# A change to a kernel

A Trainium2 kernel in raw Bass. Each change is traced through the code before it is run; then its result is given, and at the end why.

## The inputs

From the reference program:

~~~python
D_MODEL = 1024
BATCH = 1
SEQ = 256
DEPTH = 2
DEC_BATCH = 8
DEC_SEQ = 4
PAST_LEN = 2048
PAGE_SIZE = 128
SSD_HEAD_DIM = 64
SSD_INNER = D_MODEL
SSD_HEADS = SSD_INNER // SSD_HEAD_DIM
SSD_GROUPS = 2
SSD_HPG = SSD_HEADS // SSD_GROUPS
SSD_STATE = 128
SSD_CONV = 4
SSD_CHUNK = 128
SSD_CONV_DIM = SSD_INNER + 2 * SSD_GROUPS * SSD_STATE
SSD_IN = SSD_INNER + SSD_CONV_DIM + SSD_HEADS
RWKV_HEAD_DIM = 64
RWKV_DIM = D_MODEL
RWKV_HEADS = RWKV_DIM // RWKV_HEAD_DIM
RWKV_DECAY_LORA = 64
RWKV_A_LORA = 64
RWKV_GATE_LORA = 128
RWKV_IN = 3 * RWKV_DIM + RWKV_DECAY_LORA + RWKV_A_LORA + RWKV_GATE_LORA
RWKV_LN_EPS = 64e-5
MLA_HEADS = 8
MLA_NOPE = 128
MLA_ROPE = 64
MLA_QK = MLA_NOPE + MLA_ROPE
MLA_V = 128
MLA_Q_RANK = 512
MLA_KV_RANK = 256
MLA_IN = MLA_Q_RANK + MLA_KV_RANK + MLA_ROPE
MLA_OUT = MLA_HEADS * MLA_V
ROPE_BASE = 10000.0
Q_BLOCK = 128
IN_DIM = SSD_IN + RWKV_IN + MLA_IN
N_BRANCH = 3
D_FF = 2816
FFN_CONV = 3
NORM_EPS = 1e-6
~~~

The reference program's inputs, by name, type and shape:

~~~text
x_prompt: float32 [1, 256, 1024]
x_sample: float32 [8, 4, 1024]
cache_kv_latent: float32 [2, 160, 128, 256]
cache_k_rope: float32 [2, 160, 128, 64]
page_table: int32 [8, 16]
state_ssm: float32 [2, 8, 16, 64, 128]
state_ssm_conv: float32 [2, 8, 3, 1536]
state_rwkv: float32 [2, 8, 16, 64, 64]
state_rwkv_shift: float32 [2, 8, 3328]
state_ffn_conv: float32 [2, 8, 2, 5632]
norm_mix_g: float32 [2, 1024]
w_in: float32 [2, 1024, 6736]
ssd_conv_w: float32 [2, 4, 1536]
ssd_conv_b: float32 [2, 1536]
ssd_dt_bias: float32 [2, 16]
ssd_a_log: float32 [2, 16]
ssd_d: float32 [2, 16]
ssd_norm_g: float32 [2, 1024]
rwkv_shift_mu: float32 [2, 3328]
rwkv_w0: float32 [2, 1024]
rwkv_w_up: float32 [2, 64, 1024]
rwkv_a0: float32 [2, 1024]
rwkv_a_up: float32 [2, 64, 1024]
rwkv_g_up: float32 [2, 128, 1024]
rwkv_k_k: float32 [2, 1024]
rwkv_k_a: float32 [2, 1024]
rwkv_r_k: float32 [2, 16, 64]
rwkv_ln_g: float32 [2, 1024]
rwkv_ln_b: float32 [2, 1024]
mla_q_a_g: float32 [2, 512]
mla_w_q_b: float32 [2, 512, 8, 192]
mla_kv_a_g: float32 [2, 256]
mla_w_kb: float32 [2, 256, 8, 128]
mla_w_vb: float32 [2, 256, 8, 128]
mla_q_norm_g: float32 [2, 192]
mla_k_norm_g: float32 [2, 192]
w_gate: float32 [2, 1024, 3072]
b_gate: float32 [2, 3072]
w_o_ssd: float32 [2, 1024, 1024]
w_o_rwkv: float32 [2, 1024, 1024]
w_o_mla: float32 [2, 1024, 1024]
w_out: float32 [2, 1024, 1024]
norm_ffn_g: float32 [2, 1024]
ffn_w_up: float32 [2, 1024, 5632]
ffn_conv_w: float32 [2, 3, 5632]
ffn_conv_b: float32 [2, 5632]
ffn_w_down: float32 [2, 2816, 1024]
~~~

## The kernel

This version passes the check below. Parts that the changes do not touch are left out, as marked.

~~~python
from contextlib import ExitStack
import numpy as np
import concourse.bass as bass
from concourse import mybir
F32 = mybir.dt.float32
I32 = mybir.dt.int32
F32R = mybir.dt.float32r
ALU = mybir.AluOpType
ACT = mybir.ActivationFunctionType
AX = mybir.AxisListType
ds = bass.ds
P = 128
# ... lines 13 to 16 left out
NB = 8
NS = 4
NSAM = NB * NS
T = SEQ + NSAM
TOK = [(0, 128), (128, 128), (SEQ, NSAM)]
PAGES = 16
NPOOL = 160
# ... lines 24 to 29 left out
HEADS, NOPE, ROPE, QRANK, KVRANK = 8, 128, 64, 512, 256
# ... lines 31 to 40 left out
BANK = 512
# ... lines 42 to 69 left out
        at, n = CCOL[name]
# ... lines 71 to 95 left out
    for n, (first, rows) in enumerate(TOK):
# ... lines 97 to 120 left out
    def __init__(self, eng, sem, base=0):
        self.eng, self.sem, self.base, self.n = eng, sem, base, 0
# ... lines 123 to 126 left out
class Kit:
    def __init__(self, nc, dram):
        self.nc, self.d = nc, dram
    def col(self, name, j=0, n=None, rows=P):
        at, width = CCOL[name]
        return self.const[0:rows, at + j:at + (width if n is None else j + n)]
    def par(self, name, j=0, n=1):
        at, width = PCOL[name]
        return self.params[:, at + j:at + j + n]
    def ldram(self, name):
        a = self.d[name]
        names = "abcdefg"[:len(a.shape) - 1]
        s = a[ds(self.layer, 1)]
        sp = " ".join(names)
        first = f"(l {names[0]})" if names else "l"
        return s.rearrange(f"l {sp} -> {first} {' '.join(names[1:])}")
class Stage:
# ... lines 144 to 152 left out
    def sem(self, name):
        s = self.nc.alloc_semaphore(name + self.tag)
        self.sems.append(s)
        return s
    def sb(self, name, shape, dt=F32):
        return self.ctx.enter_context(self.nc.sbuf_tensor(name + self.tag, shape, dt))
    def ps(self, name, shape, dt=F32):
        return self.ctx.enter_context(self.nc.psum_tensor(name + self.tag, shape, dt))
# ... lines 161 to 176 left out
def bc(ap, n):
    return ap.unsqueeze(len(ap.shape)).to_broadcast(list(ap.shape) + [n])
def load_x(nc, k):
    with Stage(nc) as st:
# ... lines 181 to 192 stand in the diff
                for d in range(DT):
                    for n, (first, rows) in enumerate(TOK):
                        last = nc.tensor.transpose(banks[:, d, first:first + rows],
                                                   x_tm[0:rows, n, d * P:(d + 1) * P], k.col("ident", 0, rows, rows))
                    last.then_inc(transposed, 1)
            @block.vector
            def _(dve):
                for d in range(DT):
                    dve.wait_ge(transposed, d + 1)
                    nc.vector.tensor_copy(k.xT[:, d, :], banks[:, d, 0:T]).then_inc(copied, 1)
def load_unit(sp, k, ring, loaded, split, w, first_col, width, turn, slot, first):
    if not first:
        sp.wait_ge(split, (turn - 1) * RING + slot + 1)
    at = (turn * RING + slot) * width + first_col
    sp.dma_start(ring[:, slot, :].rearrange("p (t n) -> p t n", n=width),
                 w[:, ds(at, width)].rearrange("(t p) n -> p t n", p=P)).then_inc(loaded[slot], 16)
def round_unit(nc, act, ring, heads, loaded, multiplied, rounded, turn, slot, first, per=16, tiles=DT * 2):
    act.wait_ge(loaded[slot], (turn + 1) * per)
    if not first:
        act.wait_ge(multiplied, (turn - 1) * RING + (slot + 1))
    nc.scalar.copy(heads[:, slot, 0:tiles * P], ring[:, slot, 0:tiles * P]).then_inc(rounded, 1)
def rest_unit(ops, eng, ring, heads, rests, rounded, split, turn, slot, tiles=DT * 2):
    eng.wait_ge(rounded, turn * RING + (slot + 1))
    ops.tensor_tensor(rests[:, slot, 0:tiles * P], ring[:, slot, 0:tiles * P],
                            heads[:, slot, 0:tiles * P].bitcast(F32), ALU.subtract).then_inc(split, 1)
# ... lines 218 to 221 left out
def ahead(turn, slot):
# ... lines 223 to 228 stand in the diff
        ring = st.sb("mla_w", [P, 4, DT, 256])
# ... lines 230 to 232 left out
        kpeT = ring[0:ROPE, 2, :, :].rearrange("p t n -> p (t n)")[:, 0:T]
        spent = sq[:, :, :].rearrange("p a b -> p (a b)")
        lat_tm = spent[:, 0:3 * KVRANK].rearrange("p (n r) -> p n r", n=3)
        rot = spent[:, 3 * KVRANK:3 * KVRANK + 384].rearrange("p (n j c) -> p n j c", n=3, j=4)
# ... lines 237 to 250 left out
        turned, lat_kept, step = st.sem("transposed"), st.sem("latent_rows_ready"), st.sem("dve_step")
        rotated, back, back_kept, stored = st.sem("rotated"), st.sem("kpe_turned_back"), st.sem("kpe_T_ready"), st.sem("stored")
        with st.block() as block:
            @block.sync
            def _(sp):
                for q in range(4):
                    sp.dma_start(ring[:, 0, 2 * q:2 * q + 2, :],
                                 w[2 * q * P:2 * (q + 1) * P, OFF_MLA:OFF_MLA + 256].rearrange("(t p) n -> p t n", p=P)).then_inc(piece_in[q], 16)
                for i in range(1, 3):
                    sp.dma_start(ring[:, i, :, :], w[:, OFF_MLA + 256 * i:OFF_MLA + 256 * (i + 1)].rearrange("(t p) n -> p t n", p=P)).then_inc(loaded[i], 16)
                sp.wait_ge(y_summed, 2)
                for j in range(2):
                    sp.dma_start(ring[:, 3, :, j * ROPE:(j + 1) * ROPE], w[:, OFF_MLA + 768:OFF_MLA + 832].rearrange("(t p) n -> p t n", p=P)).then_inc(loaded[3], 16)
                for buf, name in ((k.w_kb, "mla_w_kb"), (k.w_vb, "mla_w_vb")):
                    sp.dma_start(buf[:, :, :], k.ldram(name).rearrange("(t p) h e -> p t (h e)", p=P)).then_inc(kv_in, 16)
                sp.wait_ge(kv_in, 32)
                sp.wait_ge(lat_kept, 2)
                sp.dma_start(k.ldram("p_kv_latent").rearrange("o (n p) r -> p (o n) r", p=P), lat_tm[:, 0:2, :]).then_inc(stored, 16)
                sp.dma_start(k.ldram("s_kv_latent").rearrange("b t r -> (b t) r"), lat_tm[0:NSAM, 2, :]).then_inc(stored, 16)
                sp.wait_ge(rotated, 3)
                sp.dma_start(k.ldram("p_k_rope").rearrange("o (n p) r -> p (o n) r", p=P), k.kpe_tm[:, 0:2, :]).then_inc(stored, 16)
                sp.dma_start(k.ldram("s_k_rope").rearrange("b t r -> (b t) r"), k.kpe_tm[0:NSAM, 2, :]).then_inc(stored, 16)
                sp.wait_ge(stored, 64)
# ... lines 274 to 315 left out
                    last = nc.tensor.transpose(banks[0:rows, 2, n * ROPE:(n + 1) * ROPE], kpeT[:, first:first + rows], k.col("ident", 0, ROPE, ROPE))
# ... lines 317 to 325 left out
                    last = nc.tensor.transpose(banks[0:ROPE, 5, first:first + rows], k.kpe_tm[0:rows, n, :], k.col("ident", 0, rows, rows))
# ... lines 327 to 370 left out
            def _(dve):
# ... lines 372 to 390 left out
                def split_piece(q):
                    t = slice(2 * q, 2 * q + 2)
                    dve.wait_ge(piece_rounded, q + 1)
                    nc.vector.tensor_tensor(rests[:, 0, t, :], ring[:, 0, t, :], heads[:, 0, t, :].bitcast(F32), ALU.subtract).then_inc(piece_split, 1)
                for n in range(2):
                    c(nc.vector.tensor_reduce(mean[:, n, :], by_head(k.y_rows, n), AX.X, ALU.add))
                    c(nc.vector.tensor_scalar(mean[:, n, :], mean[:, n, :], 1.0 / 64, None, ALU.mult))
                    nc.vector.tensor_tensor(by_head(y, n), by_head(k.y_rows, n), bc(mean[:, n, :], 64), ALU.subtract).then_inc(centred, 1)
# ... lines 399 to 427 left out
def mla_qkv(nc, k):
    with Stage(nc) as st:
# ... lines 430 to 434 left out
        gain = st.sb("qk_gain", [P, QK])
# ... lines 436 to 441 stand in the diff
        def groups(n):
# ... lines 443 to 445 left out
        with st.block() as block:
# ... lines 447 to 452 stand in the diff
                    first, rows = TOK[n]
# ... lines 454 to 473 left out
                def turns(n):
                    rows, g0 = rows_of(n), 8 * n
                    pe.wait_ge(normed, n + 1)
                    for g, (what, part, half) in enumerate(groups(n)):
                        if g0 + g >= 2:
                            pe.wait_ge(t_kept, g0 + g - 1)
# ... lines 480 to 569 left out
def mla_prompt(nc, k):
    with Stage(nc) as st:
        s = st.sb("scores", [P, 2, 384])
        pT = st.sb("probs_T", [P, 2, 384])
        top, den = st.sb("score_max", [P, 2, 2]), st.sb("prob_sum", [P, 2, 2])
# ... lines 575 to 580 stand in the diff
        normed, turned, t_kept, out, o_kept, step = (st.sem(n) for n in ("probs_normed", "probs_turned", "probs_T_ready", "head_made", "head_kept", "dve_step"))
        spans = ((0, 128), (128, 384))
# ... lines 583 to 593 stand in the diff
                    b = h % 2
                    if h >= 2:
                        pe.wait_ge(masked, h - 1)
                    for qt, (a, z) in enumerate(spans):
                        o = banks[:, b, a:z]
                        qs = slice(qt * P, (qt + 1) * P)
                        nc.tensor.matmul(o, k.qnT[:, h, qs], k.knT[:, h, 0:z - a], start=True, stop=False, skip_group_check=True)
                        last = nc.tensor.matmul(o, k.qrT[:, h, qs], k.krT[:, h, 0:z - a], start=False, stop=True, skip_group_check=True)
                    last.then_inc(scored, 1)
# ... lines 603 to 607 left out
                            last = nc.tensor.transpose(banks[0:NSAM, 6 + g % 2, i * P:(i + 1) * P], k.samT[:, g // 2, 4 * (g % 2) + i, :], k.col("ident"))
                        last.then_inc(row_turned, 1)
                def turn(h):
                    b = h % 2
                    pe.wait_ge(normed, h + 1)
                    if h >= 2:
                        pe.wait_ge(t_kept, h - 1)
                    for j in range(3):
                        last = nc.tensor.transpose(banks[:, 2 + b, j * P:(j + 1) * P], s[:, b, j * P:(j + 1) * P], k.col("ident"))
                    last.then_inc(turned, 1)
                def values(h):
                    b = h % 2
                    pe.wait_ge(t_kept, h + 1)
# ... lines 621 to 660 left out
            def _(dve):
                c = Chain(dve, step)
                causal = k.col("causal", 0, P)
                def peaks(h):
                    b = h % 2
                    dve.wait_ge(scored, h + 1)
# ... lines 667 to 692 left out
def mla_absorb(nc, k):
    with Stage(nc) as st:
        kbT = st.sb("w_kb_T", [P, HEADS, KVRANK])
        sq = st.sb("new_key_sq", [NSAM, HEADS * NOPE])
        sqp = st.sb("new_rope_sq", [NSAM, ROPE])
        ss, ssp = st.sb("new_key_sumsq", [NSAM, HEADS]), st.sb("new_rope_sumsq", [NSAM, 1])
        mask = st.sb("new_mask", [NSAM, NSAM])
# ... lines 700 to 711 stand in the diff
                    for half in range(2):
                        for i in range(4):
                            last = nc.tensor.transpose(banks[:, 2 * r + half, i * P:(i + 1) * P],
                                                       k.w_kb[:, r, (4 * half + i) * P:(4 * half + i + 1) * P], k.col("ident"))
# ... lines 716 to 721 left out
                pe.wait_ge(t_kept, 4)
# ... lines 723 to 734 left out
            def _(act):
                for r in range(2):
                    for half in range(2):
                        act.wait_ge(turned, 2 * r + half + 1)
                        nc.scalar.copy(kbT[:, 4 * half:4 * half + 4, r * P:(r + 1) * P],
                                       banks[:, 2 * r + half, :].rearrange("p (i n) -> p i n", n=P)).then_inc(t_kept, 1)
                act.wait_ge(new_made, 1)
                nc.scalar.activation(sq[:, :], banks[0:NSAM, 5:7, :], ACT.Square).then_inc(squared, 1)
                nc.scalar.activation(sqp[:, :], k.kpe_tm[0:NSAM, 2, :], ACT.Square, accum_out=ssp[:, :]).then_inc(squared, 1)
                act.wait_ge(summed, 1)
                nc.scalar.activation(ss[:, :], ss[:, :], ACT.Ln, bias=k.col("eps", rows=NSAM), scale=1.0 / QK).then_inc(inverse, 1)
                act.wait_ge(inverse, 1)
                nc.scalar.activation(ss[:, :], ss[:, :], ACT.Exp, scale=-0.5).then_inc(inverse, 1)
# ... lines 748 to 793 left out
        rows = slice(v0, v0 + VQ)
        S, tmp = k.state[:, rows, :], k.state_tmp[:, :, :]
# ... lines 796 to 806 left out
def cache_attention(nc, k):
# ... lines 808 to 812 left out
    LW = KVRANK + 1
    ROPE_AT = (10, 13)
    Q_AT = 8
    NEW = 0
# ... lines 817 to 826 stand in the diff
        sums = st.sb("latent_sums", [P, LW])
        fold = st.sb("fold_groups", [P, 32])
        free = k.w_kb[:, :, :].rearrange("p a b -> p (a b)")
        def reuse(first, *shape):
            n = int(np.prod(shape))
            letters = "abc"[:len(shape)]
            spaced = " ".join(letters)
            return free[:, first:first + n].rearrange(f"p ({spaced}) -> p {spaced}", **dict(zip(letters, shape)))
        s = reuse(0, 2, J, 32)
        ss = reuse(1088, 2, PAGES, HEADS)
        kpT = reuse(1344, 2, P)
        top, inv, diag = (reuse(1600 + 32 * n, 1, 32)[:, 0, :] for n in range(3))
        diag = diag[0:32, :]
        kpe_sq = k.samT[:, 0:2, :, :].rearrange("p a b c -> p (a b c)").rearrange("p (j c) -> p j c", c=ROPE)
        sq = st.sb("key_sq", [P, 2, KW + 32])
        ssp = st.sb("rope_sumsq", [P, PAGES])
# ... lines 843 to 851 stand in the diff
            "page_turned", "page_head_ready", "page_T_ready", "page_keys_made", "page_scored", "page_squared", "page_summed", "page_scores_kept"))
        rope_sq, rope_sum, tot, inverse = (st.sem(n) for n in ("rope_squared", "rope_summed", "sumsq_total", "inverse_root"))
        scaled, topped, top_turned, peaked, spread, shifted, exped = (st.sem(n) for n in (
            "scores_scaled", "page_max_ready", "max_turned", "max_diag_ready", "max_spread", "scores_shifted", "exp_ready"))
        outed, sums_kept, folded, divided, vmade, step, ready = (st.sem(n) for n in (
# ... lines 857 to 864 left out
        def is_first(b):
            return isinstance(b, int) and b == 0
        def is_last(b):
            return isinstance(b, int) and b == LAST
        def query_cols(slot):
            return slice(0, 32) if slot == 0 else slice(32 + KW, WQ)
        def first_key(slot):
            return 32 if slot == 0 else 0
        def score_place(x, slot):
            return (3 * x, 0) if slot == 0 else (3 * x + 2, KB - 32)
# ... lines 875 to 900 stand in the diff
                                 k.state[b:P:NB, :, :].rearrange("p v k -> p (v k)")).then_inc(rwkv_out, 16)
                sp.wait_ge(rwkv_out, 16 * NB)
            @block.gpsimd
            def _(pool):
                pool.wait_ge(rows_back, 16 * (1 + NB))
# ... lines 906 to 933 stand in the diff
                        for n in range(3):
                            cols = slice(at + n * KB, at + (n + 1) * KB)
                            for r in range(2):
                                for m, (c, w) in enumerate(((ch, wh), (ch, wl), (cl, wh))):
                                    last = nc.tensor.matmul(kbank[:, 3 * x + n, 0:KB], c[:, x, r * P:(r + 1) * P], w[:, r, cols],
                                                            start=r == 0 and m == 0, stop=r == 1 and m == 2, skip_group_check=True)
                        last.then_inc(keyed, 1)
                        bank, o = score_place(x, slot)
                        nc.tensor.matmul(kbank[:, bank, o:o + 32], kpT[:, j // 2 % 2, :], k.qr[:, x, ds(b, 1), :].rearrange("p o c -> p (o c)"),
                                         start=False, stop=True, skip_group_check=True).then_inc(scored, 1)
                        if not is_first(b):
                            finish(b - 1, 1 - slot, j)
                def finish(b, slot, at):
                    if at == TURN_TOP:
                        pe.wait_ge(topped, b + 1)
                        nc.tensor.transpose(mbank[0:32, 0:128], top[:, :], k.col("ident")).then_inc(top_turned, 1)
# ... lines 950 to 952 left out
                                         start=True, stop=True, skip_group_check=True).then_inc(spread, 1)
# ... lines 954 to 959 stand in the diff
                            last = nc.tensor.matmul(mbank[32 * g:32 * g + 32, 0:LW], s[:, slot, j, :], c, start=j < 4, stop=j + 4 >= J,
                                                    skip_group_check=True)
                        last.then_inc(outed, 1)
                    if at == FOLD:
                        pe.wait_ge(sums_kept, b + 1)
                        for r in range(2):
                            nc.tensor.matmul(mbank[:, 320 + r * 32:320 + (r + 1) * 32], sums[:, r * P:(r + 1) * P], fold[:, :],
# ... lines 967 to 973 stand in the diff
                pe.wait_ge(divided, NB)
# ... lines 975 to 980 left out
            def _(act):
                nc.scalar.copy(wh[:, :, 32:32 + KW], k.w_kb[:, :, :]).then_inc(w_heads, 1)
                def query(b, slot):
                    nc.scalar.copy(wh[:, :, query_cols(slot)], k.qa[:, :, ds(b, 1), :].rearrange("p r o c -> p r (o c)")).then_inc(q_headed, 1)
# ... lines 985 to 987 left out
                def head(b, j):
                    x = j % 2
# ... lines 990 to 999 stand in the diff
                        x = j % 2
                        if j + 2 < PAGES:
                            head(b, j + 2)
                        elif not is_last(b):
                            head(b + 1, j + 2 - PAGES)
                        act.wait_ge(scored, base + (j + 1))
# ... lines 1006 to 1020 stand in the diff
                    if at == LN:
# ... lines 1022 to 1026 left out
                    if at == NEW:
                        nc.scalar.copy(s[:, slot, PAGES, :], k.new_scores[:, ds(b, 1), :].rearrange("p o c -> p (o c)")).then_inc(new_kept, 1)
                    if at == TURN_TOP:
                        act.wait_ge(peak_ready, b + 1)
                        nc.scalar.activation(diag[:, :], k.col("ident", 0, 32, 32), ACT.Copy, scale=peak[:, 0:1]).then_inc(peaked, 1)
# ... lines 1032 to 1038 left out
            def _(dve):
                nc.vector.memset(lat[:, :, :, KVRANK:LW], 1.0).then_inc(ready, 1)
                nc.vector.memset(new_c1[:, KVRANK:LW], 1.0).then_inc(ready, 1)
                nc.vector.tensor_copy(new_c1[:, 0:KVRANK], k.new_c[:, :]).then_inc(ready, 1)
                nc.vector.tensor_reduce(fold[:, :], k.col("ident").rearrange("p (g c) -> p c g", g=4), AX.X, ALU.add).then_inc(ready, 1)
                dve.wait_ge(w_heads, 1)
                nc.vector.tensor_tensor(wl[:, :, 32:32 + KW], k.w_kb[:, :, :], wh[:, :, 32:32 + KW].bitcast(F32), ALU.subtract).then_inc(w_split, 1)
                def query_rest(b, slot):
                    dve.wait_ge(q_headed, b + 1)
                    cols = query_cols(slot)
                    nc.vector.tensor_tensor(wl[:, :, cols], k.qa[:, :, ds(b, 1), :].rearrange("p r o c -> p r (o c)"),
                                            wh[:, :, cols].bitcast(F32), ALU.subtract).then_inc(q_split, 1)
# ... lines 1051 to 1060 stand in the diff
                        x = j % 2
                        if j + 2 < PAGES:
# ... lines 1063 to 1071 stand in the diff
                            query_rest(b + 1, 1 - slot)
                        if j - 1 in ROPE_AT:
                            half = ROPE_AT.index(j - 1)
                            dve.wait_ge(rope_sq, b * 2 + (half + 1))
                            nc.vector.tensor_reduce(ssp[:, 8 * half:8 * half + 8], kpe_sq[:, :, :], AX.X, ALU.add).then_inc(rope_sum, 1)
                        if not is_first(b):
                            finish(b - 1, 1 - slot, j)
                def finish(b, slot, at):
                    if at == TOTAL:
                        dve.wait_ge(summed, b * PAGES + PAGES)
                        dve.wait_ge(rope_sum, b * 2 + 2)
                        nc.vector.tensor_tensor(ss[:, slot, :, :], ss[:, slot, :, :], bc(ssp[:, :], HEADS), ALU.add).then_inc(tot, 1)
                    if at == SCALE:
                        dve.wait_ge(inverse, b * 2 + 2)
                        dve.wait_ge(taken, b * PAGES + PAGES)
# ... lines 1087 to 1095 left out
                    if at == SPREAD:
                        dve.wait_ge(spread, b + 1)
                        nc.vector.tensor_tensor(s[:, slot, :, :], s[:, slot, :, :], mbank[:, 288:320].unsqueeze(1).to_broadcast([P, J, 32]), ALU.subtract).then_inc(shifted, 1)
                    if at == KEEP:
                        dve.wait_ge(outed, b * GROUPS + GROUPS)
                        nc.vector.tensor_copy(sums[:, :], mbank[:, 0:LW]).then_inc(sums_kept, 1)
                    if at == DIVIDE:
                        dve.wait_ge(folded, b + 1)
                        nc.vector.reciprocal(inv[:, :], mbank[:, 384:416]).then_inc(step, 1)
# ... lines 1105 to 1112 stand in the diff
def ssd_project(nc, k):
# ... lines 1114 to 1117 left out
    w = k.ldram("w_in")
# ... lines 1119 to 1124 left out
        rows = st.sb("conv_last_rows", [3 + 3 * NB, SSD_CONV_DIM])
# ... lines 1126 to 1139 left out
        turned, rows_kept, stored, dt_made = (st.sem(n) for n in ("rows_turned", "rows_kept", "rows_stored", "dt_made"))
# ... lines 1141 to 1186 left out
                            last = nc.tensor.transpose(banks[:, 7, t * NSAM:(t + 1) * NSAM], sam_rows[:, t * P:(t + 1) * P], k.col("ident", 0, NSAM, NSAM))
# ... lines 1188 to 1191 left out
                    last = nc.tensor.transpose(banks[0:27, 2 + t // 4, t % 4 * P:(t % 4 + 1) * P], last_T[:, t, :], k.col("ident"))
# ... lines 1193 to 1299 left out
def merge(nc, k):
# ... lines 1301 to 1303 left out
    with Stage(nc) as st:
# ... lines 1305 to 1319 left out
        with st.block() as block:
            @block.sync
            def _(sp):
                for u in range(NU):
                    r = u % RING
                    if u >= RING:
                        sp.wait_ge(split, u - RING + 1)
                    for g in range(2):
                        if u < N:
                            br, d = u // DT, u % DT
                            src = wg[:, gate_tile(u) * P:(gate_tile(u) + 1) * P] if g == 0 else k.ldram(branches[br][0])[:, d * P:(d + 1) * P]
                        else:
                            d = 2 * (u - N) + g
                            src = k.ldram("w_out")[:, d * P:(d + 1) * P]
                        sp.dma_start(ring[:, r, g * DT * P:(g + 1) * DT * P].rearrange("p (t n) -> p t n", n=P),
                                     src.rearrange("(t p) n -> p t n", p=P)).then_inc(loaded[r], 16)
# ... lines 1336 to 1398 left out
            def _(dve):
# ... lines 1400 to 1414 left out
                for u in range(N):
# ... lines 1416 to 1424 left out
                    ps = banks[:, 2 * (u % 4) + 1, 0:T]
# ... lines 1426 to 1438 left out
def ffn(nc, k):
# ... lines 1440 to 1442 left out
    with Stage(nc) as st:
# ... lines 1444 to 1453 left out
        rows = st.sb("conv_last_rows", [2 + 2 * NB, 3, BANK])
# ... lines 1455 to 1458 left out
        step, kept, turned, rows_kept = (st.sem(n) for n in ("dve_step", "pads_zero", "rows_turned", "rows_kept"))
        stored = [st.sem(f"rows_stored{r}") for r in range(3)]
        added = st.sem("x_added")
        squared, summed, inverse, scaled, headed, rested = (st.sem(n) for n in (
# ... lines 1463 to 1473 left out
            def _(sp):
                def unit(i, r, first):
                    if not first:
                        sp.wait_ge(split, (i - 1) * RING + r + 1)
                    for g in range(2):
                        sp.dma_start(ring[:, r, g * DT * P:(g + 1) * DT * P].rearrange("p (t n) -> p t n", n=P),
                                     wu[:, ds((i * RING + r) * P + g * D_FF, P)].rearrange("(t p) n -> p t n", p=P)).then_inc(loaded[r], 16)
                rounds(sp, FT, RING, unit)
                for u in range(FT, FT + ND):
                    r, (d, half) = u % RING, down(u)
                    sp.wait_ge(split, u - RING + 1)
                    for q, (t0, t1) in enumerate(((0, 6), (6, HT))):
                        sp.dma_start(ring[:, r, t0 * P:t1 * P].rearrange("p (t n) -> p t n", n=P),
                                     k.ldram("ffn_w_down")[(half * HT + t0) * P:(half * HT + t1) * P, d * P:(d + 1) * P].rearrange(
                                         "(t p) n -> p t n", p=P)).then_inc(loaded[r], 16)
# ... lines 1489 to 1522 left out
                            last = nc.tensor.transpose(banks[0:18, q % 6, i * P:(i + 1) * P], last_T[:, 4 * q + i, :], k.col("ident"))
# ... lines 1524 to 1653 left out
        turned, kept, stored = st.sem("x_turned"), st.sem("x_rows_ready"), st.sem("x_stored")
        with st.block() as block:
            @block.tensor
            def _(pe):
                for n, (first, rows) in enumerate(TOK):
                    for d in range(DT):
                        last = nc.tensor.transpose(banks[0:rows, 2 * n + d // 4, d % 4 * P:(d % 4 + 1) * P], k.xT[:, d, first:first + rows], k.col("ident"))
                    last.then_inc(turned, 1)
            @block.vector
            def _(dve):
                for n, (first, rows) in enumerate(TOK):
                    dve.wait_ge(turned, n + 1)
                    nc.vector.tensor_copy(x_tm[0:rows, n, :], banks[0:rows, 2 * n:2 * n + 2, :].rearrange("p a n -> p (a n)")).then_inc(kept, 1)
            @block.sync
            def _(sp):
                sp.wait_ge(kept, 3)
                sp.dma_start(k.d["y_prompt"].rearrange("o (n p) d -> p (o n) d", p=P), x_tm[:, 0:2, :]).then_inc(stored, 16)
                sp.dma_start(k.d["y_sample"].rearrange("b t d -> (b t) d"), x_tm[0:NSAM, 2, :]).then_inc(stored, 16)
                sp.wait_ge(stored, 32)
# ... lines 1673 to 1678 left out
        last = nc.tensor.matmul(total, k.col("ones"), sq[:, d, :], start=d == 0, stop=d == DT - 1, skip_group_check=True)
# ... lines 1680 to 1697 left out
def rwkv_enter(nc, k):
    UNITS = [24, 25] + list(range(8, 16)) + list(range(0, 8)) + list(range(16, 24))
# ... lines 1700 to 1719 left out
    with Stage(nc) as st:
# ... lines 1721 to 1735 left out
        rows = early[:, RWKV_IN + SSD_CONV_DIM:RWKV_IN + SSD_CONV_DIM + 4 * P].rearrange("p (t n) -> p t n", n=P)
# ... lines 1737 to 1746 left out
        squared, summed, inverse, scaled, headed, rested = (st.sem(n) for n in (
            "squared", "squares_summed", "inverse_root_ready", "norm_scaled", "norm_headed", "norm_rested"))
        turned, rows_out, stored = st.sem("last_transposed"), st.sem("last_rows_ready"), st.sem("last_stored")
# ... lines 1750 to 1753 left out
        cum_ready, before, to_end, e_before, e_end, samples_kept = (st.sem(n) for n in (
            "decay_sums_ready", "sum_before_ready", "sum_to_end_ready", "exp_before", "exp_to_end", "kk_samples_kept"))
# ... lines 1756 to 1781 left out
        with st.block() as block:
# ... lines 1783 to 1864 left out
                        last = nc.tensor.transpose(banks[0:1 + NB, 2 + done % 2, i * P:(i + 1) * P], last_T[:, first + i, :], k.col("ident"))
# ... lines 1866 to 1869 left out
                nc.tensor.transpose(banks[:, 7, 0:n], rows[0:n, 0, :], k.col("ident", 0, n, n)).then_inc(p_turned, 1)
# ... lines 1871 to 1876 left out
                            last = nc.tensor.transpose(turn_shift[:, t * NB:(t + 1) * NB], shift_rows[:, t * P:(t + 1) * P], k.col("ident", 0, NB, NB))
# ... lines 1878 to 1888 left out
                            last = nc.tensor.transpose(banks[:, 2, t * P:t * P + n], rows[0:n, t, :], k.col("ident", 0, n, n))
# ... lines 1890 to 1908 left out
            def _(act):
# ... lines 1910 to 1936 left out
                def gate(d):
                    act.wait_ge(g_made, d + 1)
                    bank = banks[:, 3 + 2 * (d % 2), :]
# ... lines 1940 to 2024 left out
            def _(dve):
# ... lines 2026 to 2032 left out
                def mix(s):
                    tile, bank = UNITS[s], banks[:, s % 2, :]
# ... lines 2035 to 2142 left out
def rwkv_tiles(nc, k):
    CHUNKS = SEQ // CH
    with Stage(nc) as st:
# ... lines 2146 to 2153 left out
        H, S = flat(k.bendT[:, :, :]), flat(k.kendT[:, :, :])
# ... lines 2155 to 2199 left out
        with st.block() as block:
            @block.tensor
            def _(pe):
# ... lines 2203 to 2214 left out
                def turn(slot, block):
                    for t in range(DT):
                        last = nc.tensor.transpose(banks[:, 2 * slot + t // 4, t % 4 * P:(t % 4 + 1) * P], block(t), k.col("ident"))
                    return last
# ... lines 2219 to 2364 left out
            def _(pool):
                for n in range(6):
                    for g in range(2):
                        if n == 0:
                            pool.wait_ge(kept["l"], g + 1)
                        else:
                            pool.wait_ge(made["z"], 2 * (n - 1) + g + 1)
                        nc.gpsimd.tensor_tensor(tiles(Ln, g), tiles(L, g), mask(f"level{n}"), ALU.mult).then_inc(level_in, 1)
# ... lines 2373 to 2429 left out
            def _(sp):
                sp.wait_ge(kept["st"], 2)
                sp.dma_start(k.ldram("p_rwkv").rearrange("o (t h) v k -> (o h v) t k", h=2), state_rows).then_inc(st_out, 16)
                sp.wait_ge(st_out, 16)
def ssd_tiles(nc, k):
    SAM = 2
    cols = [slice(first, first + rows) for first, rows in TOK]
    with Stage(nc) as st:
# ... lines 2438 to 2471 left out
        with st.block() as block:
            @block.tensor
            def _(pe):
                ident = k.col("ident")
# ... lines 2476 to 2799 left out
            def _(sp):
                for b in range(NB):
                    sp.dma_start(nat[:, b, :, :], k.ldram("state_ssm")[b:b + 1].rearrange("b (t h) p n -> (b h p) t n", h=2)).then_inc(state_in[b], 16)
                for b in range(NB):
                    sp.wait_ge(nat_ready, b + 1)
                    sp.dma_start(k.ldram("s_ssm")[b:b + 1].rearrange("b (t h) p n -> (b h p) t n", h=2), nat[:, b, :, :]).then_inc(s_out, 16)
                sp.wait_ge(p_kept, 1)
                sp.dma_start(k.ldram("p_ssm").rearrange("o (t h) p n -> (o h p) t n", h=2), xdd[:, 0, :].rearrange("p (t n) -> p t n", n=P)).then_inc(p_out, 16)
                sp.wait_ge(s_out, 16 * NB)
                sp.wait_ge(p_out, 16)
def layer_program(nc, k):
    def sb_in(scope, side="left"):
        return lambda name, shape: scope.enter_context(nc.sbuf_tensor(name, shape, F32, side=side))
# ... lines 2813 to 2815 left out
        sb = sb_in(lay, "right")
# ... lines 2817 to 2858 left out
        sb = sb_in(lay)
# ... lines 2860 to 2867 left out
def hybrid_trunk(nc, dram):
    k = Kit(nc, dram)
    with ExitStack() as ctx:
        def sb(name, shape, dt=F32):
            return ctx.enter_context(nc.sbuf_tensor(name, shape, dt))
# ... lines 2873 to 2881 left out
        k.pages = ctx.enter_context(nc.sbuf_tensor("page_ids", [1, NB * PAGES], I32))
# ... lines 2883 to 2902 left out
def kernel(**inputs):
# ... lines 2904 to 2909 left out
    for name in _INS:
        a = _np.ascontiguousarray(inputs[name])
        arrays[f"in_{name}_dram"] = a
        dram[name] = nc.dram_tensor(f"in_{name}_dram", a.shape, _mybir.dt.from_np(a.dtype), kind="ExternalInput").ap()
    c = const_array()
    arrays["in_const_dram"] = c
# ... lines 2916 to 2922 stand in the diff
    return tuple(r.results[0][f"out_{i}_dram"] for i in range(len(_OUTS)))
~~~

## The check

Each version is built for the chip and then run in the instruction-level simulator with its race detector on. The run must end, and the outputs must be finite and agree with the reference within bounds. A version can fail by a data race, a semaphore race, a deadlock, NaN or inf, wrong values, a read of memory that it has not written, or a refusal by the build. The simulator fills memory that was never written with NaN and refuses most reads of bytes that still belong to an earlier tile.

## Change 1, to the kernel above

~~~diff
--- before.py
+++ after.py
@@ -181,12 +181,15 @@
         x_tm = st.sb("x_tm", [P, 3, D])
         banks = st.ps("x_banks", [P, 8, BANK])
         loaded, transposed, copied = st.sem("x_loaded"), st.sem("x_transposed"), st.sem("x_copied")
+        page_in = st.sem("page_table_loaded")
         with st.block() as block:
             @block.sync
             def _(sp):
                 sp.dma_start(k.const[:, :], k.d["const"]).then_inc(loaded, 16)
                 sp.dma_start(x_tm[:, 0:2, :], k.d["x_prompt"].rearrange("o (n p) d -> p (o n) d", p=P)).then_inc(loaded, 16)
                 sp.dma_start(x_tm[0:NSAM, 2, :], k.d["x_sample"].rearrange("b t d -> (b t) d")).then_inc(loaded, 16)
+                sp.dma_start(k.pages[:, :], k.d["page_table"].rearrange("b (o n) -> o (b n)", o=1)).then_inc(page_in, 16)
+                sp.wait_ge(page_in, 16)
             @block.tensor
             def _(pe):
                 pe.wait_ge(loaded, 48)
@@ -223,6 +226,15 @@
     if slot + 2 < RING:
         return turn, slot + 2, isinstance(turn, int) and turn == 0
     return turn + 1, slot + 2 - RING, False
+def gather_pages(sp, k, b, pages, gathered):
+    for j in pages:
+        page = sp.value_load(k.pages[0:1, ds(b * PAGES + j, 1)], min_val=0, max_val=NPOOL - 1)
+        row = ds(page, 1)
+        sp.dma_start(k.d["page_latents"][b:b + 1, :, j, :].rearrange("o i c -> (o i) c"),
+                     k.ldram("cache_kv_latent")[row].rearrange("o (i t) r -> (o i) (t r)", t=4)).then_inc(gathered, 16)
+        sp.dma_start(k.d["page_ropes"][b:b + 1, :, j // 2, :, j % 2, :].rearrange("o i t c -> (o i) t c"),
+                     k.ldram("cache_k_rope")[row].rearrange("o (i t) c -> (o i) t c", t=4)).then_inc(gathered, 16)
+    return 32 * len(pages)
 def mla_project(nc, k):
     w = k.ldram("w_in")
     with Stage(nc) as st:
@@ -436,6 +448,7 @@
         ss = st.sb("qk_sumsq", [P, 2, HEADS])
         banks = st.ps("qkv_banks", [P, 8, BANK])
         loaded, made, step = st.sem("weights_loaded"), st.sem("rows_made"), st.sem("dve_step")
+        gathered = st.sem("pages_gathered")
         q_kept, k_kept, v_kept = st.sem("q_kept"), st.sem("k_kept"), st.sem("v_kept")
         q_rope, squared, summed, inverse, normed = (st.sem(n) for n in ("q_rotated", "squared", "summed", "inverse_root", "normed"))
         turned, t_kept = st.sem("bank_turned"), st.sem("bank_kept")
@@ -447,6 +460,8 @@
             @block.sync
             def _(sp):
                 sp.dma_start(w_q[:, :, :], k.ldram("mla_w_q_b").rearrange("(t p) h e -> p t (h e)", p=P)).then_inc(loaded, 16)
+                n = sum(gather_pages(sp, k, b, range(PAGES), gathered) for b in range(2))
+                sp.wait_ge(gathered, n)
             @block.tensor
             def _(pe):
                 def products(n):
@@ -575,6 +590,7 @@
         rows = st.sb("sample_rows", [NSAM, 6, D])
         banks = st.ps("attn_banks", [P, 8, BANK])
         row_turned, row_kept, rows_out = st.sem("rows_turned"), st.sem("rows_kept"), st.sem("rows_stored")
+        gathered = st.sem("pages_gathered")
         def row_groups(h):
             return range(2 * h, min(2 * h + 2, 12))
         scored, masked, peaked, exped = (st.sem(n) for n in ("scored", "masked", "max_ready", "exp_ready"))
@@ -583,11 +599,13 @@
         with st.block() as block:
             @block.sync
             def _(sp):
+                copied = gather_pages(sp, k, 2, range(PAGES), gathered)
                 sp.wait_ge(row_kept, 12)
                 for n in range(6):
                     sp.dma_start(k.d["scratch_vec"][n].rearrange("h r d -> r h d"),
                                  rows[:, n, :].rearrange("r (h d) -> r h d", d=64)).then_inc(rows_out, 16)
                 sp.wait_ge(rows_out, 96)
+                sp.wait_ge(gathered, copied)
             @block.tensor
             def _(pe):
                 def score(h):
@@ -700,12 +718,7 @@
         banks = st.ps("absorb_banks", [P, 8, BANK])
         turned, t_kept, made, qa_kept = st.sem("kb_turned"), st.sem("kb_T_kept"), st.sem("qa_made"), st.sem("qa_kept")
         new_made, squared, summed, inverse, step = (st.sem(n) for n in ("new_keys_made", "new_squared", "new_summed", "new_inverse", "dve_step"))
-        page_in = st.sem("page_table_loaded")
         with st.block() as block:
-            @block.sync
-            def _(sp):
-                sp.dma_start(k.pages[:, :], k.d["page_table"].rearrange("b (o n) -> o (b n)", o=1)).then_inc(page_in, 16)
-                sp.wait_ge(page_in, 16)
             @block.tensor
             def _(pe):
                 for r in range(2):
@@ -817,10 +830,14 @@
     TOTAL, LN, EXP, SCALE, TOP, TURN_TOP, SPREAD, SOFT = 0, 1, 2, 3, 4, 6, 7, 8
     VALUES = {10: (0, 8), 12: (8, J)}
     GROUPS = len(VALUES)
+    BLK = 3
+    AHEAD = 3
     KEEP, FOLD, DIVIDE = 13, 14, 15
     with Stage(nc) as st:
         lat = st.sb("latents", [P, 2, PAGES, LW])
-        kpe = st.sb("rope_keys", [P, 2, PAGES, ROPE])
+        kpe = st.sb("rope_keys", [P, 2, PAGES // 2, ROPE])
+        blk = st.sb("latent_blocks", [P, BLK, 4, 4, 2, 32])
+        rblk = st.sb("rope_blocks", [P, BLK, 2, 4, 32])
         ch, cl = st.sb("latent_T_head", [P, 2, KVRANK], F32R), st.sb("latent_T_rest", [P, 2, KVRANK], F32R)
         wh, wl = st.sb("w_kb_head", [P, 2, WQ], F32R), st.sb("w_kb_rest", [P, 2, WQ], F32R)
         new_c1 = st.sb("new_c_and_one", [P, LW])
@@ -843,9 +860,12 @@
         peak = st.sb("query_max", [32, 1])
         acc = k.qa
         kbank = st.ps("key_banks", [P, 6, BANK])
-        xbank = st.ps("turn_bank", [P, BANK])
+        xbank = st.ps("turn_bank", [P, 2 * P])
         mbank = st.ps("misc_bank", [P, BANK])
-        in_l = [[st.sem(f"latents_loaded{i}_{g}") for g in range(4)] for i in range(2)]
+        in_l = [[st.sem(f"latents_loaded{i}_{h}") for h in range(2)] for i in range(2)]
+        in_r = [st.sem(f"rope_keys_loaded{h}") for h in range(2)]
+        in_b = [st.sem(f"blocks_loaded{i}") for i in range(BLK)]
+        gathered = {b: st.sem(f"pages_gathered{b}") for b in range(3, NB)}
         w_heads, w_split, q_headed, q_split = (st.sem(n) for n in (
             "weight_heads_ready", "weights_split", "query_heads_ready", "query_split"))
         turned, headed, t_kept, keyed, scored, squared, summed, taken = (st.sem(n) for n in (
@@ -875,26 +895,51 @@
         with st.block() as block:
             @block.sync
             def _(sp):
-                def load(b, slot, g):
-                    for j in range(4 * g, 4 * g + 4):
-                        page = sp.value_load(k.pages[0:1, ds(b * PAGES + j, 1)], min_val=0, max_val=NPOOL - 1)
-                        row = ds(page, 1)
-                        sp.dma_start(lat[:, slot, j, 0:KVRANK], k.ldram("cache_kv_latent")[row].rearrange("o p r -> (o p) r")).then_inc(in_l[slot][g], 16)
-                        sp.dma_start(kpe[:, slot, j, :], k.ldram("cache_k_rope")[row].rearrange("o p r -> (o p) r")).then_inc(in_l[slot][g], 16)
-                load(0, 0, 0)
+                def load_blocks(n):
+                    b, g, i = n // 4, n % 4, n % BLK
+                    if n >= BLK:
+                        sp.wait_ge(turned, 4 * (n - BLK + 1))
+                    if b >= 3 and g == 0:
+                        sp.wait_ge(gathered[b], 32 * PAGES)
+                    latents = k.d["page_latents"][b][:, 4 * g:4 * g + 4, :].rearrange("i j (m q f) -> q i (j m) f", q=4, f=32)
+                    ropes = k.d["page_ropes"][b][:, 2 * g:2 * g + 2, :, :, :].rearrange("i j t x (h f) -> x h i (j t) f", f=32)
+                    for q in range(4):
+                        rows = slice(32 * q, 32 * q + 32)
+                        sp.dma_start(blk[rows, i, :, :, :, :].rearrange("i j t r f -> i (j t r) f"), latents[q]).then_inc(in_b[i], 16)
+                        sp.dma_start(rblk[rows, i, :, :, :].rearrange("i j t f -> i (j t) f"), ropes[q // 2, q % 2]).then_inc(in_b[i], 16)
+                def load_latents(b, half):
+                    if b >= 2:
+                        sp.wait_ge(outed, (b - 2) * GROUPS + half + 1)
+                    for t in range(4):
+                        sp.dma_start(lat[32 * t:32 * t + 32, b % 2, 8 * half:8 * half + 8, 0:KVRANK],
+                                     k.d["page_latents"][b][:, 8 * half:8 * half + 8, t * KVRANK:(t + 1) * KVRANK]).then_inc(in_l[b % 2][half], 16)
+                def load_ropes(b, half):
+                    if b >= 1:
+                        sp.wait_ge(rope_sq, (b - 1) * 2 + half + 1)
+                    for t in range(4):
+                        sp.dma_start(kpe[32 * t:32 * t + 32, half, :, :].rearrange("i (j x) c -> i j (x c)", x=2),
+                                     k.d["page_ropes"][b][:, 4 * half:4 * half + 4, t, :, :].rearrange("i j x c -> i j (x c)")).then_inc(in_r[half], 16)
+                load_blocks(0)
                 sp.dma_start(k.vec[:, :, :, :].rearrange("p n t d -> p n (t d)"),
                              k.d["scratch_vec"].rearrange("n h (b t) d -> (h b) n (t d)", b=NB)).then_inc(rows_back, 16)
                 for b in range(NB):
                     sp.dma_start(k.state[b:P:NB, :, :].rearrange("p v k -> p (v k)"),
                                  k.ldram("state_rwkv")[b:b + 1].rearrange("b h v k -> (b h) (v k)")).then_inc(rows_back, 16)
-                for slot in range(2):
-                    for g in range(1 - slot, 4):
-                        load(slot, slot, g)
-                with sp.Fori(1, NB // 2) as i:
-                    for slot in range(2):
-                        for g in range(4):
-                            sp.wait_ge(outed, i * (2 * GROUPS) + ((slot - 2) * GROUPS + g // 2 + 1))
-                            load(i * 2 + slot, slot, g)
+                load_blocks(1)
+                load_blocks(2)
+                for half in range(2):
+                    load_ropes(0, half)
+                    load_latents(0, half)
+                for b in range(NB):
+                    for g in range(4):
+                        n = 4 * b + BLK + g
+                        if n < 4 * NB:
+                            load_blocks(n)
+                        if b + 3 < NB:
+                            gather_pages(sp, k, b + 3, range(4 * g, 4 * g + 4), gathered[b + 3])
+                        if g >= 2 and b + 1 < NB:
+                            load_latents(b + 1, g - 2)
+                            load_ropes(b + 1, g - 2)
                 sp.wait_ge(pool_step, POOL_STEPS)
                 for b in range(NB):
                     sp.dma_start(k.ldram("s_rwkv")[b:b + 1].rearrange("b h v k -> (b h) (v k)"),
@@ -906,28 +951,12 @@
                 assert rwkv_sample_pool(nc, k, pool, pool_step) == POOL_STEPS
             @block.tensor
             def _(pe):
-                def turn(b, slot, uses, j):
-                    if j % 4 == 0:
-                        pe.wait_ge(in_l[slot][j // 4], uses * 128 + 128)
-                    if not (is_first(b) and j == 0):
-                        pe.wait_ge(t_kept, b * PAGES + j)
-                    for r in range(2):
-                        last = nc.tensor.transpose(xbank[:, r * P:(r + 1) * P], lat[:, slot, j, r * P:(r + 1) * P], k.col("ident"))
-                    if j % 2 == 0:
-                        pair = kpe[:, slot, j:j + 2, :].rearrange("p j c -> p (j c)")
-                        nc.tensor.transpose(xbank[:, 2 * P:3 * P], pair, k.col("ident")).then_inc(turned, 1)
-                    else:
-                        last.then_inc(turned, 1)
                 def body(b, slot, uses):
                     base = b * PAGES
                     pe.wait_ge(q_split, b + 1)
                     for j in range(PAGES):
                         x = j % 2
                         pe.wait_ge(t_kept, base + (j + 1))
-                        if j + 1 < PAGES:
-                            turn(b, slot, uses, j + 1)
-                        elif not is_last(b):
-                            turn(b + 1, 1 - slot, uses + slot, 0)
                         if not (is_first(b) and j < 2):
                             pe.wait_ge(taken, base + (j - 1))
                         at = 32 if slot else 0
@@ -954,6 +983,9 @@
                     if at in VALUES:
                         if at == min(VALUES):
                             pe.wait_ge(exped, b + 1)
+                        for half in range(2):
+                            if VALUES[at][0] == 8 * half:
+                                pe.wait_ge(in_l[slot][half], b // 2 * 64 + 64)
                         for j in range(*VALUES[at]):
                             g = j % 4
                             c = lat[:, slot, j, :] if j < PAGES else new_c1[:, :]
@@ -967,7 +999,6 @@
                                              start=True, stop=True, skip_group_check=True)
                         nc.tensor.matmul(mbank[:, 384:416], sums[:, KVRANK:LW].to_broadcast([P, P]), fold[:, :],
                                          start=True, stop=True, skip_group_check=True).then_inc(folded, 1)
-                turn(0, 0, 0, 0)
                 pe.wait_ge(w_split, 1)
                 pe.wait_ge(ready, 4)
                 seqs(pe, body, finish)
@@ -990,10 +1021,7 @@
                     act.wait_ge(turned, b * PAGES + (j + 1))
                     if not (is_first(b) and j < 2):
                         act.wait_ge(scored, b * PAGES + (j - 1))
-                    last = nc.scalar.copy(ch[:, x, :], xbank[:, 0:2 * P])
-                    if x == 0:
-                        last = nc.scalar.copy(kpT[:, j // 2 % 2, :], xbank[:, 2 * P:3 * P])
-                    last.then_inc(headed, 1)
+                    nc.scalar.copy(ch[:, x, :], xbank[:, :]).then_inc(headed, 1)
                 def body(b, slot, uses):
                     base = b * PAGES
                     for j in range(PAGES):
@@ -1006,15 +1034,16 @@
                         if not (is_first(b) and j < 2):
                             act.wait_ge(summed, base + (j - 1))
                         nc.scalar.activation(sq[:, x, :], kbank[:, 3 * x:3 * x + 3, 0:KB], ACT.Square).then_inc(squared, 1)
+                        bank, o = score_place(x, slot)
+                        nc.scalar.copy(s[:, slot, j, :], kbank[:, bank, o:o + 32]).then_inc(taken, 1)
                         if j == Q_AT and not is_first(b) and not is_last(b):
                             query(b + 1, 1 - slot)
                         if j in ROPE_AT:
                             half = ROPE_AT.index(j)
-                            for g in range(2 * half, 2 * half + 2):
-                                act.wait_ge(in_l[slot][g], uses * 128 + 128)
+                            act.wait_ge(in_r[half], b * 64 + 64)
                             if not (is_first(b) and half == 0):
                                 act.wait_ge(rope_sum, b * 2 + half)
-                            nc.scalar.activation(kpe_sq[:, :, :], kpe[:, slot, 8 * half:8 * half + 8, :], ACT.Square).then_inc(rope_sq, 1)
+                            nc.scalar.activation(kpe_sq[:, :, :], kpe[:, half, :, :], ACT.Square).then_inc(rope_sq, 1)
                         if not is_first(b):
                             finish(b - 1, 1 - slot, j)
                 def finish(b, slot, at):
@@ -1051,10 +1080,23 @@
                 query_rest(0, 0)
                 query_rest(1, 1)
                 dve.wait_ge(w_split, 1)
+                def turn(n):
+                    x, group, at = n % 2, n // 4, n % 4
+                    i = group % BLK
+                    if at == 0:
+                        dve.wait_ge(in_b[i], (group // BLK + 1) * 128)
+                    if x == 0:
+                        if n >= 4:
+                            dve.wait_ge(scored, n - 2)
+                        nc.vector.transpose(kpT[:, n // 2 % 2, :], rblk[:, i, at // 2, :, :].rearrange("p t f -> p (t f)"))
+                    if n:
+                        dve.wait_ge(t_kept, n)
+                    nc.vector.transpose(xbank[:, :].rearrange("p (r t i) -> p r t i", r=2, t=4),
+                                        blk[:, i, at, :, :, :].rearrange("p t r f -> p r t f")).then_inc(turned, 1)
                 def rest(b, j):
                     x = j % 2
                     dve.wait_ge(headed, b * PAGES + (j + 1))
-                    nc.vector.tensor_tensor(cl[:, x, :], xbank[:, 0:2 * P], ch[:, x, :].bitcast(F32), ALU.subtract).then_inc(t_kept, 1)
+                    nc.vector.tensor_tensor(cl[:, x, :], xbank[:, :], ch[:, x, :].bitcast(F32), ALU.subtract).then_inc(t_kept, 1)
                 def body(b, slot, uses):
                     base = b * PAGES
                     for j in range(PAGES):
@@ -1063,9 +1105,9 @@
                             rest(b, j + 2)
                         elif not is_last(b):
                             rest(b + 1, j + 2 - PAGES)
+                        if base + j + AHEAD < NB * PAGES:
+                            turn(base + j + AHEAD)
                         dve.wait_ge(squared, base + (j + 1))
-                        bank, o = score_place(x, slot)
-                        nc.vector.tensor_copy(s[:, slot, j, :], kbank[:, bank, o:o + 32]).then_inc(taken, 1)
                         f = first_key(slot)
                         nc.vector.tensor_reduce(ss[:, slot, j, :], sq[:, x, f:f + KW].rearrange("p (h e) -> p h e", e=NOPE), AX.X, ALU.add).then_inc(summed, 1)
                         if j == Q_AT and not is_first(b) and not is_last(b):
@@ -1105,8 +1147,11 @@
                         dve.wait_ge(step, b + 1)
                         nc.vector.tensor_tensor(acc[:, :, ds(b, 1), :].rearrange("p r o c -> p r (o c)"), mbank[:, 320:384].rearrange("p (r c) -> p r c", r=2),
                                                 inv[:, :].unsqueeze(1).to_broadcast([P, 2, 32]), ALU.mult).then_inc(divided, 1)
+                turn(0)
                 rest(0, 0)
+                turn(1)
                 rest(0, 1)
+                turn(2)
                 seqs(dve, body, finish)
                 dve.wait_ge(vmade, 1)
                 nc.vector.tensor_copy(k.o_mla[:, :, SEQ:T], mbank[:, 0:256].rearrange("p (h c) -> p h c", h=HEADS))
@@ -2916,7 +2961,8 @@
     dram["const"] = nc.dram_tensor("in_const_dram", c.shape, _mybir.dt.float32, kind="ExternalInput").ap()
     for i, (name, shape) in enumerate(_OUTS):
         dram[name] = nc.dram_tensor(f"out_{i}_dram", shape, _mybir.dt.float32, kind="ExternalOutput").ap()
-    for name, shape in (("scratch_vec", (6, 16, NSAM, 64)), ("scratch_y", (16, NSAM, 64))):
+    for name, shape in (("scratch_vec", (6, 16, NSAM, 64)), ("scratch_y", (16, NSAM, 64)),
+                        ("page_latents", (NB, 32, PAGES, 4 * KVRANK)), ("page_ropes", (NB, 32, PAGES // 2, 4, 2, ROPE))):
         dram[name] = nc.dram_tensor(name, shape, _mybir.dt.float32, kind="Internal").ap()
     hybrid_trunk(nc, dram)
     r = _run(nc, [arrays], core_ids=[0])
~~~

### Trace

1. The diff, in order.
- `load_x`: `page_in`, the load of `k.pages` and SP's wait move here from `mla_absorb`.
- `gather_pages`: new; two DRAM to DRAM copies per page into `page_latents` and `page_ropes`.
- `mla_qkv` gathers sequences 0 and 1; `mla_prompt` gathers 2; `mla_absorb` loses its SP block.
- `cache_attention` setup: `kpe` halves, `blk` and `rblk` appear, `xbank` shrinks to 256 columns, semaphores `in_l`, `in_r`, `in_b`, `gathered` are new or reshaped.
- SP: `load_blocks`, `load_latents`, `load_ropes` replace `load`, unrolled.
- PE: `turn` goes; a wait on `in_l` joins `VALUES`.
- ACT: no `kpT` copy; it now writes `s` and signals `taken`.
- DVE: `turn(n)` transposes into `kpT` and `xbank`; it loses the score copy.
- Two Internal DRAM tensors.

2. Page table. `k.pages` is entered on the context of `hybrid_trunk`, so it outlives stages. SP issues the load, waits `page_in` 16, and SP alone calls `value_load` later. Written before read.

3. Gather counts. Each page adds 32, so 16 pages return 512. `mla_qkv` waits 1024 after two sequences, and `mla_prompt` waits 512. In `cache_attention` each b from 3 to 7 has its own semaphore. Page shape: [128, 256] viewed as `(i t) r` gives [32, 1024], matching `page_latents[b, :, j, :]`. Ropes give [32, 4, 64], matching `[i, t, c]` at `j // 2`, `j % 2`.

4. Are the gathered bytes complete before they are read? `load_blocks(n)` waits `gathered[b]` 512 at g = 0. For b = 3, n = 12, reached at trip b = 2, g = 1; the gather was issued in trip 0. `load_latents(3, 0)` comes at trip 2, g = 2, after that wait on the same queue. Last: n = 28 (b = 7) at trip 6, g = 1, gathered in trip 4. All ordered by completion counts, which the Trainium skill's DMA page requires at the full increment.

5. Does the block transpose equal a full transpose? The skill's Vector page allows 32×32 blocks only. In `blk`, quadrant q holds rank r*128 + 32q + f, row i, for m = (t, r): 1024 = 8*4*32 with m = 2t + r. The block transpose puts `blk[32q+i, t, r, f]` at `xbank[32q+f, r*128+32t+i]`: rank on the partition, position 32t+i in the column. That is what `c[:, x, r*P:(r+1)*P]` needs. The position stands for key 4i+t. `load_latents` puts key 4i+t on partition 32t+i; `kpe` does the same. `kpT[32q+f, 32t+i]` with q = 2x+h puts the even page on rows 0-63 and the odd on 64-127, as the paired PE transpose did. A permutation common to scores and values leaves the sums unchanged.

6. Operands. `(j m)` merges strides 1024 and 128 with 8 m's; `(j t)` merges 512 and 128 with 4 t's. `xbank` is PSUM written by VectorE in 4-byte elements, legal. All slices start at multiples of 32.

7. `xbank` reuse. `turn(n)` waits `t_kept` n, which `rest(n-1)` raises after `headed` n, so ACT's read and DVE's own are over. First trips: turn 0, rest 0, turn 1 (t_kept 1), rest 1, turn 2; body j = 0: rest 2, turn 3. Last: page 127 at base 112, j = 12. `xbank` is 1 KiB and is allocated ahead of `mbank`. Could they share a bank? The lines do not show how the builder places them, so nothing rests on it.

8. `kpT` reuse. n = 4 overwrites pages 0 and 1's pair and waits `scored` 2. In general n-2 covers pages to n-3. It lies inside `k.w_kb`, as does `s`: DVE waits `w_split` before `turn(0)`, and ACT's wh copy finished by `w_heads`. PE reads `kpT` after `t_kept`, raised by a later DVE instruction.

9. The score copy moved to ACT. Does PE overwrite kbank under ACT's square? PE waits `taken`; the square stands just before the copy on ACT, a strict FIFO by the skill, and reads the same bank. Is `s[:, slot]` of b-2 still read by PE? ACT waits `scored` for body b, page 0; the `outed` matmuls of b-2 were issued in body b-1 at j = 10 and 12, and matmuls complete in program order. Does ACT write `s` over unread `w_kb`? `scored` follows PE's `w_split` wait. DVE's `SCALE` still waits `taken` b*16+16, now a cross-engine wait that is needed and present.

10. Buffer reuse by DMA. `load_blocks(n)` waits `turned` 4(n-2), so group n-3 is fully turned; `in_b[i]` rises by 8*16 = 128 per use and DVE waits (group//3+1)*128. `in_l` rises by 64, and PE waits b//2*64+64: at 10 half 0, at 12 half 1. `load_latents(b)` waits `outed` (b-2)*2+half+1, the matching value half. `load_ropes` waits `rope_sq` (b-1)*2+half+1. No later load can fill an earlier count.

11. Deadlock, a middle trip b of SP. g = 2: `turned` 16b+12 comes at j = 8; `outed` (b-1)*2+1 at j = 10; `rope_sq` 2b+1 at j = 10. By then blocks to 4b+5 (page 16b+23) are issued, while DVE at j = 10 needs page 16b+13. g = 3: `turned` 16b+16, `outed` at 12, `rope_sq` at 13; `in_r` half 1 was loaded a trip earlier. Next trip g = 0 needs `turned` 16b+20, blocks held. DVE's `scored` wait in body j asks for page j, which PE issues after its finish of j-1; that needs DVE steps up to j-1 only. No cycle.

12. Trip variables. `turn` uses `in_b[i]`, `if n`, `at == 0` and `base + j + AHEAD < NB * PAGES`, so b must be a Python int in `seqs`. The `isinstance` tests hint that b may be symbolic; then the list index would stop the build. The definition of `seqs` is left out, so this stays open and cannot carry the verdict.

13. Space. kpe falls 4096 bytes, `blk` adds 12288, `rblk` 3072: net 11264 per partition. The total cannot be formed.

14. Weighing. Nothing printed breaks order, shape or count. The riskiest new access is ACT's write of `s`, closed by `scored` behind PE's in-order matmuls and by `taken` at `SCALE`. What remains is build risk: `seqs`, the placement of `xbank`, space. A pass is forecast.

Verdict before the run: it passes the check (chance of passing: 69 in 100).

### Result

The version passed the check.

## Why change 1 passed

A near version failed with a data race:

~~~text
PsumBankConflict: PSUM bank conflict (core 0): Activation READ(turn_bank_8) and the earlier DVE WRITE(turn_bank_8) both use PSUM bank 6, partitions 0-31, and nothing orders them: the earlier instruction is DVE instruction #491 and engine Activation is only synchronized with DVE instructions through #490.
Prior Instruction I-13678 : DVE StreamTranspose out=[dt.float32@turn_bank_8_set+256:[[512, 128], [1, 256]]] in=[dt.float32@latent_blocks_8_set+256:[[3072, 128], [32, 2], [64, 4], [1, 32]]]  update:S[page_turned_8]++1
[cut]
~~~

From that version to this one (the hunks that bear on the fault; 2 others are left out):

~~~diff
--- before.py
+++ after.py
@@ -861,5 +861,5 @@
         acc = k.qa
         kbank = st.ps("key_banks", [P, 6, BANK])
-        xbank = st.ps("turn_bank", [P, 2, 2 * P])
+        xbank = st.ps("turn_bank", [P, 2 * P])
         mbank = st.ps("misc_bank", [P, BANK])
         in_l = [[st.sem(f"latents_loaded{i}_{h}") for h in range(2)] for i in range(2)]
@@ -1022,5 +1022,5 @@
                     if not (is_first(b) and j < 2):
                         act.wait_ge(scored, b * PAGES + (j - 1))
-                    nc.scalar.copy(ch[:, x, :], xbank[:, x, :]).then_inc(headed, 1)
+                    nc.scalar.copy(ch[:, x, :], xbank[:, :]).then_inc(headed, 1)
                 def body(b, slot, uses):
                     base = b * PAGES
@@ -1090,10 +1090,12 @@
                             dve.wait_ge(scored, n - 2)
                         nc.vector.transpose(kpT[:, n // 2 % 2, :], rblk[:, i, at // 2, :, :].rearrange("p t f -> p (t f)"))
-                    nc.vector.transpose(xbank[:, x, :].rearrange("p (r t i) -> p r t i", r=2, t=4),
+                    if n:
+                        dve.wait_ge(t_kept, n)
+                    nc.vector.transpose(xbank[:, :].rearrange("p (r t i) -> p r t i", r=2, t=4),
                                         blk[:, i, at, :, :, :].rearrange("p t r f -> p r t f")).then_inc(turned, 1)
                 def rest(b, j):
                     x = j % 2
                     dve.wait_ge(headed, b * PAGES + (j + 1))
-                    nc.vector.tensor_tensor(cl[:, x, :], xbank[:, x, :], ch[:, x, :].bitcast(F32), ALU.subtract).then_inc(t_kept, 1)
+                    nc.vector.tensor_tensor(cl[:, x, :], xbank[:, :], ch[:, x, :].bitcast(F32), ALU.subtract).then_inc(t_kept, 1)
                 def body(b, slot, uses):
                     base = b * PAGES
@@ -1147,8 +1149,8 @@
                                                 inv[:, :].unsqueeze(1).to_broadcast([P, 2, 32]), ALU.mult).then_inc(divided, 1)
                 turn(0)
+                rest(0, 0)
                 turn(1)
-                rest(0, 0)
+                rest(0, 1)
                 turn(2)
-                rest(0, 1)
                 seqs(dve, body, finish)
                 dve.wait_ge(vmade, 1)
~~~

The place easiest to break is the turn bank. `xbank` is one buffer, written by DVE's `turn`, read by ACT's `nc.scalar.copy(ch[:, x, :], xbank[:, :])` and by DVE's `rest`. The code keeps it right with `dve.wait_ge(t_kept, n)`: `rest(n-1)` raises `t_kept` to n only after `dve.wait_ge(headed, ...)` has seen n, so ACT has finished reading page n-1 before page n is written. The opening order `turn(0)`, `rest(0, 0)`, `turn(1)` lets that wait be met.

The near version had two halves, `xbank[:, x, :]`, no such wait, and `turn(0)`, `turn(1)`, `rest(0, 0)`. Different bytes, but one 2 KiB bank. The message shows a DVE StreamTranspose writing `turn_bank_8_set+256`, the second half, from `latent_blocks_8_set+256`, that is `at` 1 and `i` 0; ACT was synchronized only through #490, while the write is #491. The ACT instruction is cut off; likely the pair is `turn(1)` and the head copy of page 0. The rule comes from the message, bank 6, partitions 0-31, and the Trainium skill's PSUM page agrees: engines are kept apart by bank and quadrant, not by address. That page gives a collision as a hardware error on trn2; the near version on a chip is not run.

The trace in hindsight. The forecast was right. Step 7 decided it: it names `t_kept` n, raised by `rest(n-1)` after `headed` n, as the order that protects `xbank`, which is exactly what the near version lacked, though the closing step ranks the write of `s` as riskier. Step 12 rested on the left-out `seqs`; the build's success settles that `in_b[i]` with its trip variable was accepted. The space left open in step 13 sufficed. On step 7's doubt about `xbank` and `mbank` sharing a bank, the simulator's detector reported no conflict; the message puts the near version's turn bank in bank 6, and the placement of `mbank` is not printed.

To carry over. When a PSUM buffer's writer moves to another engine, check that each write waits for the other engine's last read anywhere in that bank and quadrant: splitting the buffer into halves of one bank does not free the writer from that wait.
